# A change to a kernel

A Trainium2 kernel in raw Bass. Each change is traced through the code before it is run; then its result is given, and at the end why.

## The inputs

From the reference program:

~~~python
D_MODEL = 2048
BATCH = 1
SEQ = 256
DEPTH = 1
CHUNK = 64
EPS = 1e-6
GLA_HEADS = 4
GLA_DK = 128
GLA_DV = 256
GLA_GATE_RANK = 16
GLA_GATE_TAU = 16.0
GDN_HEADS = 8
GDN_DK = 128
GDN_DV = 128
GDN_CONV = 4
MIX_WIDTH = GLA_HEADS * GLA_DV + GDN_HEADS * GDN_DV
GLA_QK = GLA_HEADS * GLA_DK
GLA_V = GLA_HEADS * GLA_DV
GDN_QK = GDN_HEADS * GDN_DK
GDN_V = GDN_HEADS * GDN_DV
SPLIT_SIZES = (GLA_QK, GLA_QK, GLA_V, GLA_GATE_RANK, GLA_V,
               GDN_QK, GDN_QK, GDN_V, GDN_HEADS, GDN_HEADS, GDN_V)
IN_COLS = sum(SPLIT_SIZES)
D_FF = ((8 * D_MODEL // 3 + 255) // 256) * 256
kernel_name = "hybrid_gla_gated_deltanet_block"
_drawn_inputs = setup_inputs
def setup_inputs(seed: int = 0) -> dict:
    key = jax.random.key(seed)
    ks = jax.random.split(key, 20)
    f32 = jnp.float32
    def nrm(k, shape, scale):
        return jax.random.normal(k, shape, f32) * scale
    def gain(k, n):
        return 1.0 + 0.02 * jax.random.normal(k, (n,), f32)
    dt = jnp.exp(jax.random.uniform(ks[9], (GDN_HEADS,), f32, np.log(1e-3), np.log(1e-1)))
    dt_bias = dt + jnp.log(-jnp.expm1(-dt))
    return {
        "x": jax.random.normal(ks[0], (BATCH, SEQ, D_MODEL), f32),
        "attn_norm_w": gain(ks[1], D_MODEL),
        "w_in": nrm(ks[2], (D_MODEL, IN_COLS), D_MODEL ** -0.5),
        "gla_gate_w2": nrm(ks[3], (GLA_GATE_RANK, GLA_QK), GLA_GATE_RANK ** -0.5),
        "gla_gate_b": nrm(ks[4], (GLA_QK,), 0.01),
        "gla_norm_w": gain(ks[5], GLA_DV),
        "gdn_conv_w": nrm(ks[6], (GDN_CONV, 2 * GDN_QK + GDN_V), GDN_CONV ** -0.5),
        "gdn_a_log": jnp.log(jax.random.uniform(ks[7], (GDN_HEADS,), f32, 1.0, 16.0)),
        "gdn_dt_bias": dt_bias,
        "gdn_norm_w": gain(ks[8], GDN_DV),
        "w_out": nrm(ks[10], (MIX_WIDTH, D_MODEL), MIX_WIDTH ** -0.5),
        "ffn_norm_w": gain(ks[11], D_MODEL),
        "w_gate": nrm(ks[12], (D_MODEL, D_FF), D_MODEL ** -0.5),
        "w_up": nrm(ks[13], (D_MODEL, D_FF), D_MODEL ** -0.5),
        "w_down": nrm(ks[14], (D_FF, D_MODEL), D_FF ** -0.5),
        "final_norm_w": gain(ks[15], D_MODEL),
    }
def setup_inputs(seed=0):
    import zlib
    import numpy as np
    out = dict(_drawn_inputs(seed))
    spreads = {}
    factors = {'gla_gate_b': 8.0,
     'gla_norm_w': 6.693,
     'gdn_norm_w': 7.032,
     'ffn_norm_w': 4.437,
     'final_norm_w': 2.746}
    for name, (base, spread) in spreads.items():
        noise = np.random.default_rng([zlib.crc32(name.encode()), seed]).standard_normal(out[name].shape)
        drawn = base * np.exp(spread * noise) if base else spread * noise
        out[name] = __import__('jax').numpy.asarray(drawn.astype(out[name].dtype))
    for name, factor in factors.items():
        out[name] = (out[name] * factor).astype(out[name].dtype)
    return out
~~~

## The kernel

This version passes the check below. Parts that the changes do not touch are left out, as marked.

~~~python
from contextlib import ExitStack
import concourse.bass as bass
from concourse import mybir
F32 = mybir.dt.float32
F32R = mybir.dt.float32r
ALU = mybir.AluOpType
ACT = mybir.ActivationFunctionType
AX_X = mybir.AxisListType.X
P = 128
T = 256
NB = T // P
D = 2048
KT = D // P
DFF = 5632
FT = DFF // P
EPS = 1e-6
DK = 128
GLA_HEADS, GDN_HEADS, RANK = 4, 8, 16
TAU = 16.0
TAPS = 4
BASE = 16
LOG_BASE = 4
LEVELS = 7 - LOG_BASE
BLOCKS = P // BASE
A_Q, A_K, A_V, A_LR, A_GATE = 0, 512, 1024, 2048, 2064
B_Q, B_K, B_V, B_A, B_Z = 3088, 4112, 5136, 6160, 6176
COLS = 256
UNIT = 1024
RING = 4
AHEAD = 2
PHASE_STEPS = 32
IN_BLOCKS = [c for p in range(4) for c in (B_K + COLS * p, B_Q + COLS * p, B_V + COLS * p, B_Z + COLS * p)]
IN_BLOCKS += [c for g in range(2) for c in (A_Q + COLS * g, A_K + COLS * g, A_V + 512 * g, A_V + 512 * g + COLS)]
IN_BLOCKS += [A_GATE + COLS * h for h in range(GLA_HEADS)]
NBLK = len(IN_BLOCKS)
BLK_UNITS = KT * COLS // UNIT
NARROW = BLK_UNITS
U_OUT = 1 + NBLK * BLK_UNITS
# ... lines 39 to 41 left out
GU_UNITS = 2 * BLK_UNITS
U_DOWN = U_GU + PAIRS * GU_UNITS
DOWN_UNITS = FT * 512 // UNIT
U_END = U_DOWN + 4 * DOWN_UNITS
def unit_of(ph, s):
    return 16 * ph + s // 2 + (0 if ph == 0 and s < 8 else 1)
def used_after(b):
    return BLK_UNITS if b == 0 else 1 + BLK_UNITS * (b + 1)
def evicted_after(b):
    return 1 if b == 0 else b + 2
# ... lines 52 to 58 stand in the diff
        def sb(name, words, dt=F32, stack=ctx):
            return stack.enter_context(nc.sbuf_tensor(name, [P, words], dt))
        def sem(name):
            return ctx.enter_context(nc.semaphore(name))
        def cut(t, at, *shape):
            n = 1
            for s in shape:
                n *= s
            v = t[:, at:at + n]
            if len(shape) == 2:
                return v.rearrange("p (a b) -> p a b", a=shape[0])
            if len(shape) == 3:
                return v.rearrange("p (a b c) -> p a b c", a=shape[0], b=shape[1])
            return v
# ... lines 73 to 77 left out
        big = sb("big", NB * D)
# ... lines 79 to 84 left out
        hhi, hlo = cut(hhi_t, 0, KT, T), cut(hlo_t, 0, KT, T)
        resid = cut(big, 0, NB, D)
# ... lines 87 to 93 left out
        mhi, mlo = cut(mhi_t, 0, KT, T), cut(mlo_t, 0, KT, T)
        consts = sb("consts", 8 * P, stack=mix_scope)
        mask = cut(consts, 0, 8, P)
        msum_t = sb("msum", 9 * P, F32R, mix_scope)
        msum = cut(msum_t, 0, 9, P)
        after, upto = msum[:, 0, :].bitcast(F32), msum[:, 8, :].bitcast(F32)
        kqv = cut(big, 0, 6, T)
        convd = cut(big, 6 * T, 6, T)
        sumsq = cut(big, 12 * T, 4, T)
        gkd = big[:, 0:2048].rearrange("p (b l t) -> p b l t", b=2, l=8)
        gqd = big[:, 2048:4096].rearrange("p (b l t) -> p b l t", b=2, l=8)
        work = sb("work", 2048, stack=mix_scope)
        convin = cut(work, 0, 6, T + TAPS - 1)
        gexp, gprod = cut(work, 0, 8, P), cut(work, 1024, 8, P)
        gdn_a = sb("gdn_a", 2048, stack=mix_scope)
        vtok, ktok = cut(gdn_a, 0, 4, P), cut(gdn_a, 512, 4, P)
        wup, ylow = cut(gdn_a, 1024, 4, P), cut(gdn_a, 1536, 4, P)
# ... lines 111 to 115 left out
        gam, bgam = cut(gdn_c, 0, 4, P), cut(gdn_c, 512, 4, P)
        attn, nmat, t1 = cut(gdn_c, 1024, 4, P), cut(gdn_c, 1536, 4, P), cut(gdn_c, 2048, 4, P)
# ... lines 118 to 120 left out
        stage = cut(gdn_c, 0, 2, 512)
        gdn_d = sb("gdn_d", 7 * 256 + 3 * 512, stack=mix_scope)
        z0, z1, z0d = cut(gdn_d, 0, 2, P), cut(gdn_d, 256, 2, P), cut(gdn_d, 512, 2, P)
        state, vnew = cut(gdn_d, 768, 2, P), cut(gdn_d, 1024, 2, P)
        qdec, ecum = cut(gdn_d, 1280, 2, P), cut(gdn_d, 1536, 2, P)
        gz, orms, omix = cut(gdn_d, 1792, 2, T), cut(gdn_d, 2304, 2, T), cut(gdn_d, 2816, 2, T)
# ... lines 127 to 132 left out
        gq, gk = cut(gq_t, 0, 2, 2, T), cut(gk_t, 0, 2, 2, T)
        gv = gv_t[:, :].rearrange("p (h b v) -> p h b v", h=4, b=2)
        loga_hi, loga_lo = cut(loga_hi_t, 0, NB, 512), cut(loga_lo_t, 0, NB, 512)
        loga = cut(gdn_d, 0, NB, 512)
        msum_in = cut(gdn_d, 1024, 9, P)
        tiny = sb("tiny", 12 * 16, stack=mix_scope)
        ab, gdec, beta, ecol, esuf = (cut(tiny, 32 * 0, 2, 16), cut(tiny, 32, 2, 8), cut(tiny, 48, 2, 8),
                                      cut(tiny, 64, 2, 8), cut(tiny, 80, 2, 8))
        base_t = sb("base", P + BASE, stack=mix_scope)
# ... lines 142 to 148 stand in the diff
        fhi_t = sb("ffhi", FT * T, F32R)
        flo_t = sb("fflo", FT * T, F32R)
        fhi, flo = cut(fhi_t, 0, FT, T), cut(flo_t, 0, FT, T)
        ffn_tmp = sb("ffn_tmp", 3 * 512)
        fgate, fup = ffn_tmp[:, 0:512], ffn_tmp[:, 512:1024]
        fprod = ffn_tmp[:, 1024:1536]
        final_w = sb("final_w", D)
        rb_col = [final_w[:, b * P:(b + 1) * P] for b in range(NB)]
        psd = [ctx.enter_context(nc.psum_tensor(f"psd{i}", [P, 512], F32)) for i in range(2)]
        psm = [ctx.enter_context(nc.psum_tensor(f"psm{i}", [P, 512], F32)) for i in range(6)]
        bank = psd + psm[4:6]
        raw_in = [sem(f"raw_in{i}") for i in range(RING)]
        hi_done, lo_done, unit_used = sem("hi_done"), sem("lo_done"), sem("unit_used")
        x_in = [sem(f"x_in{i}") for i in range(2 * NB)]
        vec_in_sem, gate_in, tiny_in = sem("vec_in"), sem("gate_in"), sem("tiny_in")
        pool_seq, pad_ready, cst_ready, msum_built, consts_ready = (sem("pool_seq"), sem("pad_ready"), sem("cst_ready"),
                                                                    sem("msum_built"), sem("consts_ready"))
        mask_ready = sem("mask_ready")
        ms_act, ms_dve, ms_total, ms_ln = sem("ms_act"), sem("ms_dve"), sem("ms_total"), sem("ms_ln")
        rstd_done, x_scaled0, x_scaled1 = sem("rstd_done"), sem("x_scaled0"), sem("x_scaled1")
        vec_ps, vec_done = sem("vec_ps"), sem("vec_done")
        hT_ps, hT_staged, hT_hi, hT_lo = sem("hT_ps"), sem("hT_staged"), sem("hT_hi"), sem("hT_lo")
        evicted = sem("evicted")
        ab_ps, logit_ps, ab_done, abs_done = sem("ab_ps"), sem("logit_ps"), sem("ab_done"), sem("abs_done")
        lnexp, loga_done, loga_split, gdec_step, act_tiny = sem("lnexp"), sem("loga_done"), sem("loga_split"), sem("gdec_step"), sem("act_tiny")
        cum_ps, cum_exp, tiny_done = sem("cum_ps"), sem("cum_exp"), sem("tiny_done")
        conv_step, silu_done, sq_done = sem("conv_step"), sem("silu_done"), sem("sq_done")
        nsum_ps, ln_done, rn_done, kq_normed = sem("nsum_ps"), sem("ln_done"), sem("rn_done"), sem("kq_normed")
        gu_done, decay_ps, cumb_ps, gam_done, ecum_done = (sem("gu_done"), sem("decay_ps"), sem("cumb_ps"),
                                                           sem("gam_done"), sem("ecum_done"))
# ... lines 179 to 186 stand in the diff
        ks_ps, vnew_done, z1_ps, z1_done = sem("ks_ps"), sem("vnew_done"), sem("z1_ps"), sem("z1_done")
        o_ps, osq_done, osum_ps, oln_done, orms_done, on_done = (sem("o_ps"), sem("osq_done"), sem("osum_ps"),
                                                                 sem("oln_done"), sem("orms_done"), sem("on_done"))
        omix_done, mix_hi, mix_lo = sem("omix_done"), sem("mix_hi"), sem("mix_lo")
        gsum_ps, gexp_done, gkd_done, gqd_done = sem("gsum_ps"), sem("gexp_done"), sem("gkd_done"), sem("gqd_done")
        score_ps, prod_done, gattn_done, cross_done = sem("score_ps"), sem("prod_done"), sem("gattn_done"), sem("cross_done")
        x_again, res_add, ssq_done, ss_done, r_ln, r_done = (sem("x_again"), sem("res_add"), sem("ssq_done"),
                                                             sem("ss_done"), sem("r_ln"), sem("r_done"))
        rcol_done, rb_ps, rb_done = sem("rcol_done"), sem("rb_ps"), sem("rb_done")
        g_scaled, g_silu, u_scaled, f_done, f_hi, f_lo = (sem("g_scaled"), sem("g_silu"), sem("u_scaled"),
                                                          sem("f_done"), sem("f_hi"), sem("f_lo"))
        fw_in, y_ready, stored = sem("fw_in"), sem("y_ready"), sem("stored")
# ... lines 199 to 205 left out
        def _(sp):
            def load(u, src, n=None):
                n = u if n is None else n
                sp.wait_ge(lo_done, n - RING + 1)
                sp.dma_start(ring(raw, u, src.shape[1]), src).then_inc(raw_in[slot(u)], 16)
            def rows(w, k0, nk, c0, nc_):
                return w[k0 * P:(k0 + nk) * P, bass.ds(c0, nc_)].rearrange("(k p) c -> p k c", p=P)
            for n in range(2 * NB):
                b, h = divmod(n, 2)
                at = slice(h * D // 2, (h + 1) * D // 2)
                sp.dma_start(resid[:, b, at], x_tok[:, b, at]).then_inc(x_in[n], 16)
            for u in range(RING):
                sp.dma_start(ring(raw, u, 4), rows(w_in, 4 * u, 4, IN_BLOCKS[0], COLS)).then_inc(raw_in[u], 16)
            sp.wait_ge(lo_done, 1)
            small = ring(raw, NARROW, KT)
            sp.dma_start(small[:, :, 0:RANK], rows(w_in, 0, KT, A_LR, RANK)).then_inc(raw_in[0], 16)
            sp.dma_start(small[:, :, 32:48], rows(w_in, 0, KT, B_A, 16)).then_inc(raw_in[0], 16)
# ... lines 223 to 238 stand in the diff
            for u in range(U_OUT, U_GU):
                c, q = divmod(u - U_OUT, OUT_UNITS)
                load(u, rows(w_out, OUT_ORDER[2 * q], 2, 512 * c, 512))
            with sp.Fori(0, PAIRS) as i:
                for q in range(GU_UNITS):
                    w = w_gate if q < BLK_UNITS else w_up
                    load(U_GU + q, rows(w, 4 * (q % BLK_UNITS), 4, i * COLS, COLS), i * GU_UNITS + (U_GU + q))
            sp.dma_start(final_w[:, :], final_norm_w.partition_broadcast(P)).then_inc(fw_in, 16)
            with sp.Fori(0, 2) as cc:
                for u in range(2 * DOWN_UNITS):
                    c, q = divmod(u, DOWN_UNITS)
                    load(U_DOWN + u, rows(w_down, 2 * q, 2, cc * 1024 + 512 * c, 512),
                         cc * (2 * DOWN_UNITS) + (U_DOWN + u))
            for n in range(4):
                sp.wait_ge(y_ready, n + 1)
                b, h = divmod(n, 2)
                sp.dma_start(out_tok[:, b, 1024 * h:1024 * (h + 1)],
                             resid[:, b, 1024 * h:1024 * (h + 1)]).then_inc(stored, 16)
            sp.wait_ge(stored, 64)
        @block.gpsimd
        def _(pool):
# ... lines 260 to 270 left out
            then(nc.gpsimd.memset(cst[:, 1:2], DK * EPS))
# ... lines 272 to 294 left out
            then(nc.gpsimd.memset(block_neg, -1.0))
            v = block_neg.rearrange("p (n c) -> p n c", c=BASE)
            keep(v, ALU.is_ge, 0, [[-BASE, BLOCKS], [0, BASE]], 1)
            keep(v, ALU.is_ge, BASE - 1, [[BASE, BLOCKS], [0, BASE]], -1)
            nc.gpsimd.memset(cst[:, 2:3], 1.0).then_inc(mask_ready, 1)
            def gla_q(n):
                head, b = divmod(n, 2)
                g, h = divmod(head, 2)
# ... lines 303 to 305 left out
                nc.gpsimd.tensor_tensor(gqd[:, b], gexp, gq[:, g, h:h + 1, b * P:(b + 1) * P].to_broadcast([P, 8, P]),
                                        ALU.mult).then_inc(gqd_done, 1)
            for p in range(4):
                pool.wait_ge(nmat_done, p + 1)
                for i in range(LEVELS):
                    n, lev = LEVELS * p + i, LOG_BASE + i
                    if n >= 2:
                        pool.wait_ge(t1_ps, n - 1)
                    nc.gpsimd.tensor_tensor(nmask[:, n % 2], nmat, mask[:, lev:lev + 1, :].to_broadcast([P, 4, P]),
                                            ALU.mult).then_inc(nmask_done, 1)
# ... lines 316 to 318 left out
        def _(act):
# ... lines 320 to 346 left out
            act.dma_start(alog_b, gdn_a_log.partition_broadcast(P)).then_inc(tiny_in, 16)
            act.dma_start(dtb_b, gdn_dt_bias.partition_broadcast(P)).then_inc(tiny_in, 16)
# ... lines 349 to 378 left out
            def evict(b):
# ... lines 380 to 384 left out
                elif b < 16 and b % 4 < 3:
                    p, j = divmod(b, 4)
# ... lines 387 to 393 left out
                elif b < 24:
                    g, j = divmod(b - 16, 4)
                    if j == 0:
                        copy(gq[:, g], two, scale=DK ** -0.5).then_inc(evicted, 1)
# ... lines 398 to 435 left out
            def out_norm(n, ps, sum_ps, width, dv, s, s0):
                if s == s0:
                    act.wait_ge(o_ps, n + 1)
                    if n:
                        act.wait_ge(on_done, n)
                    nc.scalar.activation(orms, ps, ACT.Square).then_inc(osq_done, 1)
                if s == s0 + 1:
                    act.wait_ge(osum_ps, n + 1)
                    o = orms.rearrange("p a t -> p (a t)")[:, 0:width]
                    rsqrt(o, sum_ps, o, 1.0 / dv, eps_c, oln_done, n + 1, orms_done)
            def gdn(p, s):
                n = p + 1
                if s == 1:
# ... lines 449 to 453 left out
                    rsqrt(sumsq[:, 2:4], psm[1][:, :].rearrange("p (h t) -> p h t", h=2), sumsq[:, 2:4], float(DK),
                          dk_eps_c, ln_done, 2 * p + 2, rn_done)
                if s == 2:
                    act.wait_ge(decay_ps, n)
                    act.wait_ge(cumb_ps, n)
                    nc.scalar.activation(gam, psm[4][:, :].rearrange("p (j t) -> p j t", j=4), ACT.Exp).then_inc(gam_done, 1)
                    nc.scalar.activation(ecum, psm[5][:, 0:T].rearrange("p (h t) -> p h t", h=2), ACT.Exp).then_inc(ecum_done, 1)
                if s == 3:
                    act.wait_ge(vT_ps, n)
# ... lines 463 to 485 stand in the diff
                for hb in range(4):
                    h, b = divmod(hb, 2)
                    head, n = 2 * g + h, 4 * g + hb
                    s0 = 1 + 6 * hb
                    if s == s0:
                        if hb == 0:
                            lnexp_tables()
# ... lines 493 to 502 left out
                    if b:
                        out_norm(4 + head, psm[5][:, :].rearrange("p (a t) -> p a t", a=2), psm[4][:, T:2 * T], T, 2 * DK,
# ... lines 505 to 508 left out
            for ph in range(7):
                for s in range(PHASE_STEPS):
# ... lines 511 to 513 left out
                    if s % 2 == 0:
                        split_hi(unit_of(ph, s) + AHEAD)
# ... lines 516 to 592 left out
        def _(dve):
            def split_lo(u, n=None):
                n = u if n is None else n
                dve.wait_ge(hi_done, n + 1)
                at = slice(slot(u) * UNIT, (slot(u) + 1) * UNIT)
                nc.vector.tensor_tensor(wlo[:, at], raw[:, at], whi[:, at].bitcast(F32), ALU.subtract).then_inc(lo_done, 1)
            def rms_x(b):
                dve.wait_ge(x_in[2 * b + 1], 16)
                v = resid[:, b, D // 2:]
                nc.vector.tensor_tensor_reduce(gq_t[:, 0:D // 2], v, v, 1.0, 0.0, ALU.mult, ALU.add,
# ... lines 603 to 608 left out
                nc.vector.tensor_scalar(resid[:, b, 0:D // 2], resid[:, b, 0:D // 2], stat[:, 6 + b:7 + b], None, ALU.mult)\
                    .then_inc(x_scaled0, 1)
            def split_hT(n):
                b, g = divmod(n, 4) if n < 8 else ((n - 8) % 2, (n - 8) // 2)
                k, at = slice(4 * g, 4 * g + 4), slice(b * P, (b + 1) * P)
                s = stage[:, n % 2, :].rearrange("p (k t) -> p k t", k=4)
                dve.wait_ge(hT_staged, 4 * n + 4)
                nc.vector.tensor_copy(hhi[:, k, at], s).then_inc(hT_hi, 1)
                dve.wait_ge(hT_hi, n + 1)
                nc.vector.tensor_tensor(hlo[:, k, at], s, hhi[:, k, at].bitcast(F32), ALU.subtract).then_inc(hT_lo, 1)
# ... lines 619 to 625 left out
            def setup(s):
# ... lines 627 to 640 left out
                if s == 12:
# ... lines 642 to 646 left out
                    for b in range(NB):
                        nc.vector.scalar_tensor_tensor(out=gdec[:, b, :], in0=tmp_a[:, b, :], scalar=-1.0, in1=expa,
                                                       op0=ALU.mult, op1=ALU.mult).then_inc(gdec_step, 1)
# ... lines 650 to 658 left out
                if s == 17:
                    dve.wait_ge(cum_exp, 1)
                    dve.wait_ge(gdec_step, 5)
                    nc.vector.tensor_tensor(bsuf, beta, esuf, ALU.mult).then_inc(tiny_done, 1)
                    nc.vector.tensor_scalar(necol, ecol, -1.0, None, ALU.mult).then_inc(tiny_done, 1)
                if s == 24:
                    dve.wait_ge(mask_ready, 1)
                    nc.vector.tensor_tensor(t1[:, 0, :], ident[:, :], block_neg, ALU.mult).then_inc(eye_step, 1)
                    dve.wait_ge(eye_step, 1)
                    nc.vector.tensor_reduce(eye_neg, t1[:, 0, :].rearrange("p (n c) -> p c n", n=BLOCKS), AX_X, ALU.add)\
                        .then_inc(eye_step, 1)
            def conv(p, j):
# ... lines 671 to 677 left out
                for tap in range(TAPS):
                    for h in range(2):
# ... lines 680 to 682 left out
                        if tap == 0:
                            ins = nc.vector.tensor_scalar(dst, src, conv_w[:, c:c + 1], None, ALU.mult)
                        else:
                            dve.wait_ge(conv_step, 24 * p + 8 * j + 2 * tap - 1 + h)
                            ins = nc.vector.scalar_tensor_tensor(out=dst, in0=src, scalar=conv_w[:, c:c + 1], in1=dst,
                                                                 op0=ALU.mult, op1=ALU.add)
                        ins.then_inc(conv_step, 1)
            def square(p, j):
                dve.wait_ge(silu_done, 3 * p + j + 1)
                if p:
                    dve.wait_ge(kq_normed, 2 * p)
                nc.vector.tensor_tensor(sumsq[:, 2 * j:2 * j + 2], kqv[:, 2 * j:2 * j + 2], kqv[:, 2 * j:2 * j + 2],
                                        ALU.mult).then_inc(sq_done, 1)
            def decays(p):
# ... lines 697 to 701 left out
                for j in range(4):
                    h, b = divmod(j, 2)
                    nc.vector.tensor_scalar(gam[:, j, :], upto, gdec[:, b, 2 * p + h:2 * p + h + 1], None, ALU.mult)\
                        .then_inc(gu_done, 1)
            base_steps = 2 + 4 * (BASE - 1)
            def gdn(p, s):
                n = p + 1
                if s in (1, 2):
                    j = s - 1
                    dve.wait_ge(rn_done, 2 * p + j + 1)
                    nc.vector.tensor_tensor(kqv[:, 2 * j:2 * j + 2], kqv[:, 2 * j:2 * j + 2], sumsq[:, 2 * j:2 * j + 2],
                                            ALU.mult).then_inc(kq_normed, 1)
                if s == 2:
                    dve.wait_ge(gam_done, n)
                    for j in range(4):
                        h, b = divmod(j, 2)
                        nc.vector.scalar_tensor_tensor(out=bgam[:, j, :], in0=gam[:, j, :],
                                                       scalar=beta[:, b, 2 * p + h:2 * p + h + 1], in1=upto,
                                                       op0=ALU.mult, op1=ALU.mult).then_inc(bgam_done, 1)
                if s == 3:
                    dve.wait_ge(bgam_done, 4 * n)
                    dve.wait_ge(kk_ps, n)
                    nc.vector.tensor_tensor(nmat, psm[0][:, :].rearrange("p (j t) -> p j t", j=4), bgam, ALU.mult)\
                        .then_inc(nmat_done, 1)
                    dve.wait_ge(nmat_done, n)
                    nc.vector.tensor_tensor(t1, nmat, block_neg.unsqueeze(1).to_broadcast([P, 4, P]), ALU.mult)\
                        .then_inc(base_step, 1)
                    dve.wait_ge(base_step, base_steps * p + 1)
                    nc.vector.tensor_reduce(base_n, t1.rearrange("p j (n c) -> p j c n", n=BLOCKS), AX_X, ALU.add)\
                        .then_inc(base_n_done, 1)
# ... lines 732 to 747 stand in the diff
                                            block_neg.rearrange("p (n c) -> p n c", n=BLOCKS).unsqueeze(1)
                                            .to_broadcast([P, 4, BLOCKS, BASE]), ALU.mult).then_inc(w_done, 1)
                if s == 4:
                    dve.wait_ge(qk_ps, n)
                    nc.vector.tensor_tensor(attn, psm[1][:, :].rearrange("p (j t) -> p j t", j=4), bgam, ALU.mult)\
                        .then_inc(attn_done, 1)
# ... lines 754 to 761 stand in the diff
                            .then_inc(y_done, 1)
# ... lines 763 to 793 stand in the diff
            def gla(g, s):
                for hb in range(4):
                    h, b = divmod(hb, 2)
                    head, n = 2 * g + h, 4 * g + hb
                    s0 = 1 + 6 * hb
                    if s == s0 + 1:
                        dve.wait_ge(gexp_done, 2 * n + 2)
                        if n >= 2:
                            dve.wait_ge(score_ps, n - b)
                        nc.vector.tensor_tensor(gkd[:, b], gexp, gk[:, g, h:h + 1, b * P:(b + 1) * P].to_broadcast([P, 8, P]),
                                                ALU.mult).then_inc(gkd_done, 1)
                    if s == s0 + 5:
# ... lines 806 to 808 left out
                        for k in range(2):
                            nc.vector.tensor_tensor(gprod[:, 4 * k:4 * k + 4], psm[2 + k][:, :].rearrange("p (l t) -> p l t", l=4),
                                                    mask[:, 4 * k:4 * k + 4], ALU.mult).then_inc(prod_done, 1)
# ... lines 812 to 816 left out
                    if s == s0 + 9 and b:
                        dve.wait_ge(orms_done, 5 + head)
                        o = orms.rearrange("p a t -> p (a t)")[:, 0:T]
                        for a in range(2):
                            ins = nc.vector.scalar_tensor_tensor(out=gon[:, head, a * T:(a + 1) * T], in0=psm[5][:, a * T:(a + 1) * T],
                                                                 scalar=gla_w[:, a:a + 1], in1=o, op0=ALU.mult, op1=ALU.mult)
                            if a:
                                ins.then_inc(on_done, 1)
            def gate(head, part):
                if part == 0:
# ... lines 827 to 829 left out
                    nc.vector.tensor_tensor(omix, gon[:, head, :].rearrange("p (a t) -> p a t", a=2), gz, ALU.mult)\
                        .then_inc(omix_done, 1)
                else:
                    dve.wait_ge(mix_hi, 5 + head)
                    k = slice(2 * head, 2 * head + 2)
                    nc.vector.tensor_tensor(mlo[:, k, :], omix, mhi[:, k, :].bitcast(F32), ALU.subtract).then_inc(mix_lo, 1)
            for ph in range(7):
                for s in range(PHASE_STEPS):
                    if ph == 0 and s == 8:
                        split_lo(NARROW + AHEAD)
                    if s % 2 == 0:
                        split_lo(unit_of(ph, s) + AHEAD)
# ... lines 842 to 879 left out
            def gate_scale(n):
                two = fgate.rearrange("p (a t) -> p a t", a=2)
                nc.vector.tensor_tensor(two, psd[0][:, :].rearrange("p (a t) -> p a t", a=2),
                                        rb[:, :].unsqueeze(1).to_broadcast([P, 2, T]), ALU.mult).then_inc(g_scaled, 1)
            def up_and_product(n, lo_out, hi_in):
                dve.wait_ge(unit_used, n * GU_UNITS + (U_GU + GU_UNITS))
                nc.vector.tensor_tensor(fup.rearrange("p (a t) -> p a t", a=2), psd[1][:, :].rearrange("p (a t) -> p a t", a=2),
                                        rb[:, :].unsqueeze(1).to_broadcast([P, 2, T]), ALU.mult).then_inc(u_scaled, 1)
                dve.wait_ge(u_scaled, n + 1)
                dve.wait_ge(g_silu, n + 1)
                nc.vector.tensor_tensor(fprod, fup, fgate, ALU.mult).then_inc(f_done, 1)
# ... lines 891 to 901 left out
            for b in range(NB):
                nc.vector.tensor_scalar(rb_col[b], ones[:, :], stat[:, 20 + b:21 + b], None, ALU.mult).then_inc(rcol_done, 1)
            for q in range(3, GU_UNITS):
                split_lo(U_GU + q + AHEAD)
                if q == 4:
                    dve.wait_ge(unit_used, U_GU + BLK_UNITS)
# ... lines 908 to 910 left out
            with dve.Fori(1, PAIRS) as i:
                for q in range(GU_UNITS):
                    split_lo(U_GU + q + AHEAD, i * GU_UNITS + (U_GU + q + AHEAD))
                    if q == 4:
                        dve.wait_ge(unit_used, i * GU_UNITS + (U_GU + BLK_UNITS))
# ... lines 916 to 927 left out
            for n in range(4):
                b, h = divmod(n, 2)
                v = resid[:, b, 1024 * h:1024 * (h + 1)]
                nc.vector.scalar_tensor_tensor(out=v, in0=v, scalar=stat[:, 20 + b:21 + b],
                                               in1=final_w[:, 1024 * h:1024 * (h + 1)], op0=ALU.mult, op1=ALU.mult)\
                    .then_inc(y_ready, 1)
        @block.tensor
        def _(pe):
            def mm(o, w, m, start=True, stop=True):
                return nc.tensor.matmul(o, w, m, start=start, stop=stop, skip_group_check=True)
            def three(o, wh, wl, xh, xl, start, stop):
                mm(o, wh, xh, start, False)
                mm(o, wh, xl, False, False)
                return mm(o, wl, xh, False, stop)
# ... lines 942 to 950 left out
            for n in range(8):
                b, g = divmod(n, 4)
# ... lines 953 to 956 left out
            def dense(ps, u, k0, half, tokens_on_partitions=False, signal=True):
                wh, wl = ring(whi, u, 4), ring(wlo, u, 4)
                for k in (2 * half, 2 * half + 1):
                    kt = k0 + k
                    for a in range(2):
                        o = ps[:, a * T:(a + 1) * T]
                        start, stop = kt == 0 and a == 0, kt == KT - 1
                        at = slice(a * P, (a + 1) * P)
                        if tokens_on_partitions:
                            mm(o, hhi[:, kt, at], wh[:, k, :], start, False)
                            mm(o, hhi[:, kt, at], wl[:, k, :], False, False)
                            ins = mm(o, hlo[:, kt, at], wh[:, k, :], False, stop)
                        else:
                            ins = three(o, wh[:, k, at], wl[:, k, at], hhi[:, kt, :], hlo[:, kt, :], start, stop)
                if half:
                    ins.then_inc(unit_used, 1)
            def setup(s):
                if s == 9:
# ... lines 975 to 980 left out
                    for b in range(NB):
                        mm(psm[1 + b][:, :], lowrank[0:RANK, b * P:(b + 1) * P], w2_sb, True, False)
                        mm(psm[1 + b][:, :], ones[0:1, :], gb_sb, False, True).then_inc(logit_ps, 1)
                if s == 15:
                    pe.wait_ge(gdec_step, 5)
                    pe.wait_ge(consts_ready, 1)
                    mm(psm[3][:, 0:16], upto, gdec.rearrange("p b h -> p (b h)"))
                    mm(psm[3][:, 16:32], after, gdec.rearrange("p b h -> p (b h)")).then_inc(cum_ps, 1)
            def gdn(p, s):
                n = p + 1
                if s == 0:
# ... lines 992 to 994 left out
                    for j in range(2):
                        pe.wait_ge(sq_done, 2 * p + j + 1)
                        mm(psm[j][:, :], ones[:, :], sumsq[:, 2 * j:2 * j + 2].rearrange("p h t -> p (h t)")).then_inc(nsum_ps, 1)
                if s == 1:
# ... lines 999 to 1002 left out
                    mm(psm[4][:, :], after, gam.rearrange("p j t -> p (j t)")).then_inc(decay_ps, 1)
                    mm(psm[5][:, 0:T].rearrange("p (h t) -> p h t", h=2), ones[:, :],
                       gam.rearrange("p (h b) t -> p h b t", b=2)[:, :, 1, :]).then_inc(cumb_ps, 1)
                    for j in range(4):
                        h, b = divmod(j, 2)
                        ins = nc.tensor.transpose(psm[2][:, j * P:(j + 1) * P], kqv[:, 4 + h, b * P:(b + 1) * P], ident[:, :])
                    ins.then_inc(vT_ps, 1)
                if s == 3:
                    pe.wait_ge(kq_normed, 2 * p + 1)
                    for j in range(4):
                        h, b = divmod(j, 2)
# ... lines 1014 to 1016 left out
                    for j in range(4):
                        h, b = divmod(j, 2)
                        k = kqv[:, h, b * P:(b + 1) * P]
                        ins = mm(psm[0][:, j * P:(j + 1) * P], k, k)
                    ins.then_inc(kk_ps, 1)
                if s == 4:
                    pe.wait_ge(kq_normed, 2 * n)
                    for j in range(4):
                        h, b = divmod(j, 2)
# ... lines 1026 to 1039 stand in the diff
                        pe.wait_ge(ktok_done, n)
                        for j in range(4):
                            ins = mm(psm[3][:, j * P:(j + 1) * P], nmask[:, (LEVELS * p + i) % 2, j, :], ylow[:, j, :])
                        ins.then_inc(t1_ps, 1)
                    else:
                        pe.wait_ge(t1_done, LEVELS * p + i + 1)
                        pe.wait_ge(w_done, (1 + LEVELS) * p + 1 + i)
                        if i == 0:
                            pe.wait_ge(ecum_done, n)
                        if i < LEVELS - 1:
                            for j in range(4):
                                ins = mm(psm[5][:, j * P:(j + 1) * P], wup[:, j, :], t1[:, j, :])
                            ins.then_inc(yd_ps, 1)
# ... lines 1053 to 1081 stand in the diff
                        o = psm[4][:, h * T:(h + 1) * T]
                        mm(o[:, 0:P], z0[:, h, :], attn[:, 2 * h, :])
# ... lines 1084 to 1090 stand in the diff
                for hb in range(4):
                    h, b = divmod(hb, 2)
                    head, n = 2 * g + h, 4 * g + hb
                    s0 = 1 + 6 * hb
                    if s == s0:
                        if n == 0:
                            pe.wait_ge(mask_ready, 1)
                            pe.wait_ge(loga_split, 2)
                            pe.wait_ge(s_done, 4)
                        for k in range(2):
# ... lines 1101 to 1103 left out
                            mm(psm[k][:, :], loga_hi[:, b, head * P:(head + 1) * P], sums, True, False)
                            mm(psm[k][:, :], loga_lo[:, b, head * P:(head + 1) * P], sums, False, True).then_inc(gsum_ps, 1)
                    if s == s0 + 4:
# ... lines 1107 to 1112 left out
                        for lev in range(7):
                            i = lev + 1 - b
                            mm(psm[2 + lev // 4][:, (lev % 4) * P:(lev % 4 + 1) * P], gkd[:, b, i, :], gqd[:, b, i, :])
                        at = slice(b * P, (b + 1) * P)
                        ins = mm(psm[3][:, 3 * P:], gk[:, g, h, at], gq[:, g, h, at])
                        if b:
                            pe.wait_ge(on_done, 4 + head)
                            ins = mm(psm[4][:, 0:P], gkd[:, 0, 0, :], gqd[:, 1, 7, :])
                        ins.then_inc(score_ps, 1)
                    if s == s0 + 7 and b:
# ... lines 1123 to 1125 left out
                        for a in range(2):
                            o = psm[5][:, a * T:(a + 1) * T]
                            c = slice(a * P, (a + 1) * P)
                            mm(o, gv[:, head, 0, c], gattn[:, h, 0:2, :].rearrange("p i t -> p (i t)"), a == 0, False)
                            ins = mm(o[:, P:T], gv[:, head, 1, c], gattn[:, h, 2, :], False, True)
                        ins.then_inc(o_ps, 1)
                    if s == s0 + 8 and b:
                        pe.wait_ge(osq_done, 5 + head)
                        mm(psm[4][:, T:2 * T], ones[:, :], orms[:, 0, :], True, False)
                        mm(psm[4][:, T:2 * T], ones[:, :], orms[:, 1, :], False, True).then_inc(osum_ps, 1)
            for ph in range(7):
                for s in range(PHASE_STEPS):
                    blk, half = 4 * ph + s // 8, s % 2
                    u = unit_of(ph, s)
# ... lines 1140 to 1147 left out
                    if half == 0:
# ... lines 1149 to 1151 left out
                    dense(psd[blk % 2], u, 4 * (s // 2 % 4), half, 16 <= blk < 24 and blk % 4 >= 2)
# ... lines 1153 to 1158 left out
            def dense_rows(first_bank, u, act_hi, act_lo, tiles, first, last):
                wh, wl = ring(whi, u, 2), ring(wlo, u, 2)
                for k in range(2):
                    kt = tiles[k]
                    for b in range(NB):
                        at = slice(b * P, (b + 1) * P)
                        o = bank[first_bank + b][:, :]
                        mm(o, act_hi[:, kt, at], wh[:, k, :], first and k == 0, False)
                        mm(o, act_hi[:, kt, at], wl[:, k, :], False, False)
                        ins = mm(o, act_lo[:, kt, at], wh[:, k, :], False, last and k == 1)
# ... lines 1169 to 1189 left out
            def gate_or_up(ps, u, q):
                for half in range(2):
                    dense(ps, u, 4 * (q % BLK_UNITS), half)
            for q in range(GU_UNITS):
# ... lines 1194 to 1199 left out
                gate_or_up(psd[q // BLK_UNITS], u, q)
# ... lines 1201 to 1205 left out
                if q == 3:
                    pe.wait_ge(rcol_done, 2)
                    for b in range(NB):
                        ins = mm(psm[0][:, b * P:(b + 1) * P], rb_col[b], ident[:, :])
                    ins.then_inc(rb_ps, 1)
            with pe.Fori(1, PAIRS) as i:
                for q in range(GU_UNITS):
# ... lines 1213 to 1217 left out
                    gate_or_up(psd[q // BLK_UNITS], U_GU + q, q)
# ... lines 1219 to 1231 left out
def kernel(**inputs):
# ... lines 1233 to 1238 left out
    for name in _INS:
        a = _np.ascontiguousarray(inputs[name])
        arrays[f"in_{name}_dram"] = a
        args.append(nc.dram_tensor(f"in_{name}_dram", a.shape, _mybir.dt.from_np(a.dtype), kind="ExternalInput").ap())
# ... lines 1243 to 1246 left out
~~~

## The check

Each version is built for the chip and then run in the instruction-level simulator with its race detector on. The run must end, and the outputs must be finite and agree with the reference within bounds. A version can fail by a data race, a semaphore race, a deadlock, NaN or inf, wrong values, a read of memory that it has not written, or a refusal by the build. The simulator fills memory that was never written with NaN and refuses most reads of bytes that still belong to an earlier tile. The race detector takes semaphore waits and drains, with what follows from them, as order. Queue order serves between TensorE's matmuls and transposes, except in the row-tile case below; on another engine it does not order a compute instruction's write after an earlier compute instruction's read, whatever the distance. It also counts as data races, when nothing orders them, two engines on one PSUM bank and 32-partition quadrant, reads included; two matmuls from different row tiles of one tiling mode into one bank and quadrant; and two Pool instructions in which different Q7 cores both read or both write the same 16 partitions, the cores being counted from each operand's start partition. A wait on an engine's compute instruction covers its earlier compute instructions. Most reads of SBUF or PSUM bytes last written under another tensor's name are refused, padding included.

## Change 1, to the kernel above

~~~diff
--- before.py
+++ after.py
@@ -52,7 +52,6 @@
 OUT_ORDER = list(range(8, KT)) + list(range(8))
 def hybrid_block(nc, x, attn_norm_w, w_in, gla_gate_w2, gla_gate_b, gla_norm_w, gdn_conv_w, gdn_a_log,
                  gdn_dt_bias, gdn_norm_w, w_out, ffn_norm_w, w_gate, w_up, w_down, final_norm_w, out):
-    base_dram = nc.dram_tensor("base_dram", (BLOCKS, BASE, 4, BASE), F32).ap()
     x_tok = x.rearrange("a (b p) d -> p (a b) d", p=P)
     out_tok = out.rearrange("a (b p) d -> p (a b) d", p=P)
     with ExitStack() as ctx:
@@ -142,7 +141,8 @@
         block_neg = base_t[:, 0:P]
         eye_neg = base_t[:, P:P + BASE]
         base_n, base_w = cut(gdn_a, 1536, 4, BASE), cut(gdn_a, 1536 + 4 * BASE, 4, BASE)
-        base_rows = cut(big, 12 * T, BASE, 4, BASE)
+        half = BASE // 2
+        sel = [cut(big, 12 * T, half, 4, BASE), cut(big, 12 * T + 2 * BASE * BASE, half, 4, half)]
         bsuf, necol, tmp_a, tmp_b = cut(tiny, 96, 2, 8), cut(tiny, 112, 2, 8), cut(tiny, 128, 2, 8), cut(tiny, 144, 2, 8)
         alog_b, dtb_b, expa = tiny[:, 160:168], tiny[:, 168:176], tiny[:, 176:184]
         mix_scope.close()
@@ -179,8 +179,8 @@
         bgam_done, vT_ps, kT_ps, kk_ps, qk_ps = sem("bgam_done"), sem("vT_ps"), sem("kT_ps"), sem("kk_ps"), sem("qk_ps")
         vtok_done, ktok_done, nmat_done, attn_done, qdec_done = (sem("vtok_done"), sem("ktok_done"), sem("nmat_done"),
                                                                  sem("attn_done"), sem("qdec_done"))
-        neg_ready, eye_step, base_n_done, base_out, base_in, base_step = (
-            sem("neg_ready"), sem("eye_step"), sem("base_n_done"), sem("base_out"), sem("base_in"), sem("base_step"))
+        neg_ready, eye_step, base_n_done, sel_done, rows_ps, base_step = (
+            sem("neg_ready"), sem("eye_step"), sem("base_n_done"), sem("sel_done"), sem("rows_ps"), sem("base_step"))
         nmask_done, w_done, wT_ps, y_done = sem("nmask_done"), sem("w_done"), sem("wT_ps"), sem("y_done")
         t1_ps, t1_done, wd_ps, yd_ps = sem("t1_ps"), sem("t1_done"), sem("wd_ps"), sem("yd_ps")
         z0_ps, z0_done, z0d_done, s_ps, s_done = sem("z0_ps"), sem("z0_done"), sem("z0d_done"), sem("s_ps"), sem("s_done")
@@ -223,16 +223,6 @@
             for u in range(NARROW + 1, U_OUT):
                 b, q = divmod(u - 1, BLK_UNITS)
                 load(u, rows(w_in, 4 * q, 4, IN_BLOCKS[b], COLS))
-                p, at = divmod(u - unit_of(1, 0), 4 * BLK_UNITS)
-                if 0 <= p < 4 and at == 6:
-                    sp.wait_ge(base_n_done, p + 1)
-                    sp.dma_start(base_dram.rearrange("n s j t -> (n s) j t"), base_n).then_inc(base_out, 16)
-                if 0 <= p < 4 and at == 7:
-                    sp.wait_ge(base_out, 16 * (p + 1))
-                    sp.wait_ge(kq_normed, 2 * (p + 1))
-                    for n in range(BLOCKS):
-                        sp.dma_start(base_rows[n * BASE:(n + 1) * BASE],
-                                     base_dram[n:n + 1].partition_broadcast(BASE)).then_inc(base_in, 16)
             sp.wait_ge(score_ps, 8)
             for b in range(NB):
                 sp.dma_start(resid[:, b, :], x_tok[:, b, :]).then_inc(x_again, 16)
@@ -463,23 +453,23 @@
                     copy(vtok, psm[2][:, :].rearrange("p (j t) -> p j t", j=4)).then_inc(vtok_done, 1)
                     act.wait_ge(kT_ps, n)
                     copy(ktok, psm[3][:, :].rearrange("p (j t) -> p j t", j=4)).then_inc(ktok_done, 1)
-                if s == 13:
+                if s == 15:
                     act.wait_ge(wT_ps, n)
                     copy(ylow, psm[2][:, :].rearrange("p (j t) -> p j t", j=4)).then_inc(y_done, 1)
-                if 14 <= s < 20 and s % 2 == 0:
-                    act.wait_ge(t1_ps, LEVELS * p + (s - 12) // 2)
+                if 16 <= s < 22 and s % 2 == 0:
+                    act.wait_ge(t1_ps, LEVELS * p + (s - 14) // 2)
                     copy(t1, psm[3][:, :].rearrange("p (j t) -> p j t", j=4)).then_inc(t1_done, 1)
-                if s == 20:
+                if s == 22:
                     act.wait_ge(z0_ps, n)
                     copy(z0, psm[0][:, 0:T].rearrange("p (h t) -> p h t", h=2)).then_inc(z0_done, 1)
-                if s == 21:
+                if s == 23:
                     act.wait_ge(s_ps, n)
                     copy(state, psm[1][:, 0:T].rearrange("p (h t) -> p h t", h=2)).then_inc(s_done, 1)
-                if s == 23:
+                if s == 25:
                     act.wait_ge(z1_ps, n)
                     copy(z1, psm[3][:, 0:T].rearrange("p (h t) -> p h t", h=2)).then_inc(z1_done, 1)
-                out_norm(p, psm[4][:, :].rearrange("p (h t) -> p h t", h=2), psm[5][:, :], 512, DK, s, 24)
-                if s == 26:
+                out_norm(p, psm[4][:, :].rearrange("p (h t) -> p h t", h=2), psm[5][:, :], 512, DK, s, 26)
+                if s == 28:
                     act.wait_ge(omix_done, n)
                     copy(mhi[:, 8 + 2 * p:10 + 2 * p, :], omix).then_inc(mix_hi, 1)
             def gla(g, s):
@@ -732,16 +722,25 @@
                     if p == 0:
                         dve.wait_ge(eye_step, 2)
                     nc.vector.tensor_copy(base_w, eye_neg.unsqueeze(1).to_broadcast([P, 4, BASE])).then_inc(base_step, 1)
-                if s == 8:
-                    dve.wait_ge(base_in, 16 * BLOCKS * n)
-                if 8 <= s < 13:
-                    for r in range(3 * (s - 8), 3 * (s - 8) + 3):
+                if s == 3:
+                    dve.wait_ge(base_n_done, n)
+                    for i in range(2):
+                        cols = slice(half * i, BASE)
+                        nc.vector.tensor_tensor(sel[i], base_n[:, :, cols].unsqueeze(1).to_broadcast([P, half, 4, BASE - half * i]),
+                                                eye_neg[:, half * i:half * (i + 1)].unsqueeze(2).unsqueeze(3)
+                                                .to_broadcast([P, half, 4, BASE - half * i]), ALU.mult).then_inc(sel_done, 1)
+                if 5 <= s < 15:
+                    for r in range((s - 5) * 3 // 2, (s - 4) * 3 // 2):
+                        i = r // half
+                        if r % half == 0:
+                            dve.wait_ge(rows_ps, 2 * p + i + 1)
+                        row = psm[4 + i][:, 0:half * 4 * (BASE - half * i)].rearrange("p (s j t) -> p s j t", s=half, j=4)
                         for j in range(4):
                             dve.wait_ge(base_step, base_steps * p + (4 * r + j - 1 if r else 2))
-                            nc.vector.scalar_tensor_tensor(out=base_w[:, j, r + 1:], in0=base_rows[:, r, j, r + 1:],
+                            nc.vector.scalar_tensor_tensor(out=base_w[:, j, r + 1:], in0=row[:, r % half, j, r + 1 - half * i:],
                                                            scalar=base_w[:, j, r:r + 1], in1=base_w[:, j, r + 1:],
                                                            op0=ALU.mult, op1=ALU.add).then_inc(base_step, 1)
-                if s == 12:
+                if s == 14:
                     dve.wait_ge(base_step, base_steps * n)
                     nc.vector.tensor_tensor(wup.rearrange("p j (n c) -> p j n c", n=BLOCKS),
                                             base_w.unsqueeze(2).to_broadcast([P, 4, BLOCKS, BASE]),
@@ -754,8 +753,8 @@
                     dve.wait_ge(ecum_done, n)
                     dve.wait_ge(kq_normed, 2 * n)
                     nc.vector.tensor_tensor(qdec, kqv[:, 2:4, P:T], ecum, ALU.mult).then_inc(qdec_done, 1)
-                if 14 <= s < 20 and s % 2:
-                    i = (s - 14) // 2
+                if 16 <= s < 22 and s % 2:
+                    i = (s - 16) // 2
                     if i < LEVELS - 1:
                         dve.wait_ge(yd_ps, (LEVELS - 1) * p + i + 1)
                         nc.vector.tensor_tensor(ylow, ylow, psm[5][:, :].rearrange("p (j t) -> p j t", j=4), ALU.subtract)\
@@ -763,31 +762,31 @@
                     dve.wait_ge(wd_ps, LEVELS * p + i + 1)
                     nc.vector.tensor_tensor(wup, wup, psm[4][:, :].rearrange("p (j t) -> p j t", j=4), ALU.subtract)\
                         .then_inc(w_done, 1)
-                if s == 20:
+                if s == 22:
                     dve.wait_ge(z0_done, n)
                     if p == 0:
                         dve.wait_ge(tiny_done, 2)
                     for h in range(2):
                         nc.vector.tensor_scalar(z0d[:, h, :], z0[:, h, :], bsuf[:, 0, 2 * p + h:2 * p + h + 1], None,
                                                 ALU.mult).then_inc(z0d_done, 1)
-                if s == 22:
+                if s == 24:
                     dve.wait_ge(ks_ps, n)
                     for h in range(2):
                         nc.vector.scalar_tensor_tensor(out=vnew[:, h, :], in0=psm[2][:, h * P:(h + 1) * P],
                                                        scalar=necol[:, 1, 2 * p + h:2 * p + h + 1], in1=vtok[:, 2 * h + 1, :],
                                                        op0=ALU.mult, op1=ALU.add).then_inc(vnew_done, 1)
-                if s == 25:
+                if s == 27:
                     dve.wait_ge(orms_done, n)
                     if p:
                         dve.wait_ge(mix_lo, p)
                     nc.vector.tensor_tensor(omix, psm[4][:, :].rearrange("p (h t) -> p h t", h=2), orms, ALU.mult)\
                         .then_inc(on_done, 1)
-                if s == 26:
+                if s == 28:
                     dve.wait_ge(on_done, n)
                     dve.wait_ge(evicted, evicted_after(4 * p + 3))
                     nc.vector.scalar_tensor_tensor(out=omix, in0=omix, scalar=gdn_w, in1=gz, op0=ALU.mult, op1=ALU.mult)\
                         .then_inc(omix_done, 1)
-                if s == 27:
+                if s == 29:
                     dve.wait_ge(mix_hi, n)
                     k = slice(8 + 2 * p, 10 + 2 * p)
                     nc.vector.tensor_tensor(mlo[:, k, :], omix, mhi[:, k, :].bitcast(F32), ALU.subtract).then_inc(mix_lo, 1)
@@ -1026,14 +1025,19 @@
                         at = slice(b * P, (b + 1) * P)
                         ins = mm(psm[1][:, j * P:(j + 1) * P], kqv[:, h, at], kqv[:, 2 + h, at])
                     ins.then_inc(qk_ps, 1)
-                if s == 13:
+                if s == 5:
+                    for i in range(2):
+                        pe.wait_ge(sel_done, 2 * p + i + 1)
+                        mm(psm[4 + i][:, 0:half * 4 * (BASE - half * i)], block_neg,
+                           sel[i].rearrange("p s j t -> p (s j t)")).then_inc(rows_ps, 1)
+                if s == 15:
                     pe.wait_ge(w_done, (1 + LEVELS) * p + 1)
                     pe.wait_ge(vtok_done, n)
                     for j in range(4):
                         ins = nc.tensor.transpose(psm[2][:, j * P:(j + 1) * P], wup[:, j, :], ident[:, :])
                     ins.then_inc(wT_ps, 1)
-                if 14 <= s < 20:
-                    i = (s - 14) // 2
+                if 16 <= s < 22:
+                    i = (s - 16) // 2
                     if s % 2 == 0:
                         pe.wait_ge(nmask_done, LEVELS * p + i + 1)
                         pe.wait_ge(y_done, LEVELS * p + i + 1)
@@ -1053,29 +1057,29 @@
                         for j in range(4):
                             ins = mm(psm[4][:, j * P:(j + 1) * P], t1[:, j, :], wup[:, j, :])
                         ins.then_inc(wd_ps, 1)
-                if s == 20:
+                if s == 22:
                     pe.wait_ge(w_done, (1 + LEVELS) * n)
                     for h in range(2):
                         ins = mm(psm[0][:, h * P:(h + 1) * P], wup[:, 2 * h, :], vtok[:, 2 * h, :])
                     ins.then_inc(z0_ps, 1)
-                if s == 21:
+                if s == 23:
                     pe.wait_ge(z0d_done, 2 * n)
                     pe.wait_ge(attn_done, n)
                     for h in range(2):
                         ins = mm(psm[1][:, h * P:(h + 1) * P], ktok[:, 2 * h, :], z0d[:, h, :])
                     ins.then_inc(s_ps, 1)
-                if s == 22:
+                if s == 24:
                     pe.wait_ge(s_done, n)
                     for h in range(2):
                         ins = mm(psm[2][:, h * P:(h + 1) * P], kqv[:, h, P:T], state[:, h, :])
                     ins.then_inc(ks_ps, 1)
-                if s == 23:
+                if s == 25:
                     pe.wait_ge(vnew_done, 2 * n)
                     pe.wait_ge(t1_done, LEVELS * n)
                     for h in range(2):
                         ins = mm(psm[3][:, h * P:(h + 1) * P], wup[:, 2 * h + 1, :], vnew[:, h, :])
                     ins.then_inc(z1_ps, 1)
-                if s == 24:
+                if s == 26:
                     pe.wait_ge(z1_done, n)
                     pe.wait_ge(qdec_done, n)
                     for h in range(2):
@@ -1084,7 +1088,7 @@
                         mm(o[:, P:T], z1[:, h, :], attn[:, 2 * h + 1, :], True, False)
                         ins = mm(o[:, P:T], state[:, h, :], qdec[:, h, :], False, True)
                     ins.then_inc(o_ps, 1)
-                if s == 25:
+                if s == 27:
                     pe.wait_ge(osq_done, n)
                     mm(psm[5][:, :], ones[:, :], orms.rearrange("p a t -> p (a t)")).then_inc(osum_ps, 1)
             def gla(g, s):
~~~

### Trace

1. Hunks in order.
- Drops `base_dram`.
- Replaces `base_rows` by `sel[0]` and `sel[1]` in `big` from word 12*T = 3072.
- Semaphores `base_out`, `base_in` become `sel_done`, `rows_ps`.
- SP loses the two base DMAs and the waits on `base_n_done`, `base_out`, `kq_normed`.
- ACT `gdn`: steps 13 to 26 move two later.
- DVE: `sel` products at s == 3; row recurrence over s 5..14 reading `psm[4 + i]`; `wup` at s == 14.
- DVE and PE: later steps move by two.
- PE: at s == 5, two matmuls of `block_neg` by `sel[i]` into `psm[4]` and `psm[5]`, incrementing `rows_ps`.

2. Shapes. `half` = 8. `sel[0]` is 8*4*16 = 512 words, 3072..3583. `sel[1]` is 8*4*8 = 256 words, 3584..3839. Both lie in the old 1024-word range and in `big`. The outputs are 512 and 256 fp32 columns, each within one 2 KiB bank. All `sel` operands have shape [P, 8, 4, 16 or 8]. The vector products read SBUF only. The recurrence takes one tensor from PSUM, one from SBUF and an SBUF pointer scalar. These are legal.

3. Values. `block_neg` is -1 within each 16-wide diagonal block. `eye_neg[p, c]`, the reduction of `ident * block_neg`, is -1 where p % 16 == c. So `sel[i][p, s]` is -`base_n[p]` where p % 16 == 8*i + s, else 0. The matmul sums over p inside the block with weight -1, giving `base_n` of row 8*i + s on every partition of its block. That equals what the removed DMA broadcast delivered. `block_neg` is symmetric, so the implied transpose changes nothing.

4. Loop trips. s = 5: range(0, 1), r = 0. s = 6: range(1, 3). s = 10: range(7, 9), where r = 8 has i = 1 and waits `rows_ps` at 2p+2. s = 14: range(13, 15), the last r = 14. For r = 14 the column start is 14 + 1 - 8 = 7, one element, matching `base_w[:, j, 15:]`. All 15 rows are covered. The `base_step` total is 2 + 60 = 62 = `base_steps`, since `sel` uses its own semaphore. Counts close.

5. Is the `sel` write ordered after the `sumsq` reads of the same words? The last vector reads are the `kq_normed` products at s 1 and 2. The DVE waits `bgam_done` at 4*n, whose instructions follow those products, so the wait covers them. The PE and ACT users of `sumsq` precede `rn_done`, which was already waited. `square` for the next p overwrites the area after the DVE has waited `rows_ps` at 2p+2, provided it is issued later. `square` waits on `silu_done`; its dispatch is in left-out lines. No fault is shown here.

6. Are `base_n` and `eye_neg` complete before `sel` reads them? `dve.wait_ge(base_n_done, n)` covers the first, and for p == 0 `dve.wait_ge(eye_step, 2)` precedes. `block_neg` comes from Pool under `mask_ready`, which the DVE waited before making `eye_neg`, so `sel_done` carries it to PE. This closes.

7. Bank `psm[4]` at PE s == 5. Its earlier content is the decay output, read on ACT by `gam` at s == 2. The DVE waits `gam_done` at n before `bgam`, then `bgam_done`, then makes `sel`. PE waits `sel_done` at 2p+1. The chain gam, bgam, sel, matmul is complete, so this bank closes.

8. Bank `psm[5]` at PE s == 5, i == 1. Its earlier content is the `cumb_ps` matmul over columns 0..255. ACT reads it after `gam`: `nc.scalar.activation(ecum, psm[5][:, 0:T]..., ACT.Exp).then_inc(ecum_done, 1)`. Does any wait place that read before the write of columns 0..255 by the new matmul? PE waits only `sel_done` at 2p+2 there. `gam_done` is attached to the instruction before `ecum`, so it says nothing of `ecum` finishing.

9. Search for another path. The only printed DVE wait on `ecum_done` stands at s == 4 with `qdec`, after both `sel` products at s == 3, so `sel_done` does not carry it. Between `bgam` and `sel` the DVE waits `bgam_done`, `kk_ps`, `nmat_done`, `base_step`, `base_n_done` and `eye_step`: DVE or PE results, none from a later ACT instruction. PE at s == 4 waits `kq_normed` at 2*n, which rests on `rn_done` from ACT s == 1.

10. Can the weight stream supply the order? ACT calls `split_hi(unit_of(ph, s) + AHEAD)` on even s. The unit used at s 4 and 5 was split at s == 0, before `ecum` at s == 2. The DVE's `split_lo` at s == 2 needs the ACT split of s == 2, printed near the top of the ACT step; the left-out lines just before it have room for the extra NARROW split, and the `gdn` call apparently follows. The split of s == 4 does lie behind `ecum`, but PE first needs it at s == 8. Bank rotation waits on `evicted` concern earlier blocks. No printed path covers the read.

11. The wait meant for this bank remains at its old user: `if i == 0: pe.wait_ge(ecum_done, n)` sits in the odd branch of `16 <= s < 22`, at s == 17. PE writes `psm[5]` at s == 5, twelve steps earlier. The first case is p = 0, where `ecum_done` reaching 1 is awaited too late. The Trainium skill's PSUM page says a TensorE write beside a ScalarE read on one bank and quadrant is a collision which the hardware does not arbitrate; separate engines have only semaphores for order. Left-out lines 1014 to 1016 sit in the kT transpose part of PE s == 3 and could in principle hold a wait, though the printed neighbours leave room for little more than the transpose and its increment.

12. Remaining places. `psm[4]` is next written by `wd` at s == 17 after `w_done`, which follows the row reads; `psm[5]` by `yd` likewise. `ylow` overlays `base_n` and `base_w`, and its copy at s == 15 waits `wT_ps`, behind the `wup` product. The two-step shift is uniform on ACT, DVE and PE, and ends at s == 29 of 32. The ACT `silu` position against the later `ks_ps` is left out.

13. Weighing: arithmetic, counts and operands hold. The one fault shown is that the write of `psm[5]` by the rows matmul is unordered with the ACT read for `ecum`. A detector working from waits should report it in the first pair whatever the actual timing. The expected failure is a data race on a PSUM bank, with a residual chance that a left-out wait orders it.

Verdict before the run: it fails with a data race (chance of passing: 14 in 100).

### Result

The version was refused by the build.

~~~text
AssertionError: matmul output free dimension mismatch: expected 512 (rhs free dimension), but got 64
  line 933, in hybrid_block: @block.tensor
  line 1160, in _: gdn(ph - 1, s)
  line 1031, in gdn: mm(psm[4 + i][:, 0:half * 4 * (BASE - half * i)], block_neg,
  line 936, in mm: return nc.tensor.matmul(o, w, m, start=start, stop=stop, skip_group_check=True)
~~~

## Trying a fix

The message sets an output of 64 columns against a moving operand of 512, at the new rows matmul on PE. The operand `sel[0]` was shaped with `half = BASE // 2` = 8: 8*4*16 = 512. On PE, however, `blk, half = 4 * ph + s // 8, s % 2` makes `half` a local of `_`, and the nested `gdn` reads that one. At s == 5 it is 1, and 1*4*16 = 64. The change set this off by reusing the name. A repair needs a distinct name for the constant at its definition and at every new DVE and PE use; the PE loop has left-out lines, so its name stays. Steps 8 to 11 also found the write of `psm[5]` unordered with the `ecum` read, so PE must wait on `ecum_done` first.

~~~diff
--- before.py
+++ after.py
@@ -142,6 +142,6 @@
         eye_neg = base_t[:, P:P + BASE]
         base_n, base_w = cut(gdn_a, 1536, 4, BASE), cut(gdn_a, 1536 + 4 * BASE, 4, BASE)
-        half = BASE // 2
-        sel = [cut(big, 12 * T, half, 4, BASE), cut(big, 12 * T + 2 * BASE * BASE, half, 4, half)]
+        hbase = BASE // 2
+        sel = [cut(big, 12 * T, hbase, 4, BASE), cut(big, 12 * T + 2 * BASE * BASE, hbase, 4, hbase)]
         bsuf, necol, tmp_a, tmp_b = cut(tiny, 96, 2, 8), cut(tiny, 112, 2, 8), cut(tiny, 128, 2, 8), cut(tiny, 144, 2, 8)
         alog_b, dtb_b, expa = tiny[:, 160:168], tiny[:, 168:176], tiny[:, 176:184]
@@ -726,17 +726,17 @@
                     dve.wait_ge(base_n_done, n)
                     for i in range(2):
-                        cols = slice(half * i, BASE)
-                        nc.vector.tensor_tensor(sel[i], base_n[:, :, cols].unsqueeze(1).to_broadcast([P, half, 4, BASE - half * i]),
-                                                eye_neg[:, half * i:half * (i + 1)].unsqueeze(2).unsqueeze(3)
-                                                .to_broadcast([P, half, 4, BASE - half * i]), ALU.mult).then_inc(sel_done, 1)
+                        cols = slice(hbase * i, BASE)
+                        nc.vector.tensor_tensor(sel[i], base_n[:, :, cols].unsqueeze(1).to_broadcast([P, hbase, 4, BASE - hbase * i]),
+                                                eye_neg[:, hbase * i:hbase * (i + 1)].unsqueeze(2).unsqueeze(3)
+                                                .to_broadcast([P, hbase, 4, BASE - hbase * i]), ALU.mult).then_inc(sel_done, 1)
                 if 5 <= s < 15:
                     for r in range((s - 5) * 3 // 2, (s - 4) * 3 // 2):
-                        i = r // half
-                        if r % half == 0:
+                        i = r // hbase
+                        if r % hbase == 0:
                             dve.wait_ge(rows_ps, 2 * p + i + 1)
-                        row = psm[4 + i][:, 0:half * 4 * (BASE - half * i)].rearrange("p (s j t) -> p s j t", s=half, j=4)
+                        row = psm[4 + i][:, 0:hbase * 4 * (BASE - hbase * i)].rearrange("p (s j t) -> p s j t", s=hbase, j=4)
                         for j in range(4):
                             dve.wait_ge(base_step, base_steps * p + (4 * r + j - 1 if r else 2))
-                            nc.vector.scalar_tensor_tensor(out=base_w[:, j, r + 1:], in0=row[:, r % half, j, r + 1 - half * i:],
+                            nc.vector.scalar_tensor_tensor(out=base_w[:, j, r + 1:], in0=row[:, r % hbase, j, r + 1 - hbase * i:],
                                                            scalar=base_w[:, j, r:r + 1], in1=base_w[:, j, r + 1:],
                                                            op0=ALU.mult, op1=ALU.add).then_inc(base_step, 1)
@@ -1027,7 +1027,8 @@
                     ins.then_inc(qk_ps, 1)
                 if s == 5:
+                    pe.wait_ge(ecum_done, n)
                     for i in range(2):
                         pe.wait_ge(sel_done, 2 * p + i + 1)
-                        mm(psm[4 + i][:, 0:half * 4 * (BASE - half * i)], block_neg,
+                        mm(psm[4 + i][:, 0:hbase * 4 * (BASE - hbase * i)], block_neg,
                            sel[i].rearrange("p s j t -> p (s j t)")).then_inc(rows_ps, 1)
                 if s == 15:
~~~

With the constant under its own name, the outputs are 8*4*16 = 512 and 8*4*8 = 256 columns and match both `sel` views. The wait on `ecum_done` at n places the `ecum` read before the write of `psm[5]`; ACT reaches that read from `decay_ps` and `cumb_ps` of PE step 1, so no cycle appears. The remaining risk is a left-out wait or reuse that the two-step shift disturbs, such as ACT `silu` against `ks_ps`. It weighs less than the closed faults. Chance of passing: 77 in 100.

The patched version passed the check.

The run confirms that the patched version builds and passes, though it was not run on a chip. The patch cures the fault for the check and keeps the whole change. The rename and `pe.wait_ge(ecum_done, n)` were tried together, so the run does not prove that the wait was needed. The wait makes PE wait at s == 5 for ACT's `ecum` read. Renaming the PE loop's variable, with every use of it, would also separate the two names; that was not tried.

## Why change 1 failed

The deciding rule is Python's: a name assigned anywhere in a function is local to it unless declared `global` or `nonlocal` there, and functions nested in it that do not bind the name themselves take that binding before any further out. The code shows both bindings, and the message states the builder's rule that a matmul's output and rhs free dimensions agree. In the printed code before the change, `hybrid_block` itself binds no such name and no `gdn` reads one.

For the race, PE's write and ACT's read of one bank and quadrant need a semaphore path between them; before the change `psm[5]` was next written at the old step 15, behind `ecum_done`.

On a chip. The build refuses this version, so no program exists and nothing reaches a chip.

The trace in hindsight. Step 2 went wrong: "The outputs are 512 and 256 fp32 columns" took `half` as 8 in every engine's function. In the PE code it is 1, so the outputs are 64 and 1 * 4 * (16 - 1) = 60 columns against 512 and 256. Step 13's "arithmetic, counts and operands hold" repeats the slip, and step 3's matmul could not be built. Looking for other assignments of the new name would have shown it.

The race of steps 8 to 11, the rows matmul into `psm[5]` against ACT's read for `ecum`, was not run, since the build stopped first. It is likely a second fault of the failing version: no printed path orders the pair. The patched version does not have it, because it waits `ecum_done` at `s == 5` before the matmuls. Even so, a build refusal precedes any race, so the data race that step 13 and the verdict expect could not be the result.

To carry over. When a change adds a variable in an outer function that nested engine functions read, check whether any of them assigns the same name, loop targets included, and recompute the new operands' shapes with the value each closure really sees.
